# A change to a kernel

A Trainium2 kernel in raw Bass. Each change is traced through the code before it is run; then its result is given, and at the end why.

## The inputs

From the reference program:

~~~python
D_MODEL = 1024
BATCH = 1
SEQ = 256
DEPTH = 2
DEC_BATCH = 1
DEC_SEQ = 64
PAST_LEN = 256
CHUNK = 64
Q_BLOCK = 128
EPS = 1e-6
NEG_INF = -1e30
H_A = 4
DK_A = 32
DV_A = 64
GLA_RANK = 16
GLA_TAU = 16.0
H_D = 4
DK_D = 64
DV_D = 128
H_R = 4
DK_R = 64
DV_R = 64
ROPE_BASE = 10000.0
D_FF = 2816
W_GLA = H_A * DV_A
W_DIFF = H_D * DV_D
W_RET = H_R * DV_R
D_MIX = W_GLA + W_DIFF + W_RET
IN_SPLITS = (GLA_RANK, H_A * DK_A, H_A * DK_A, W_GLA, W_GLA,
             2 * H_D * DK_D, 2 * H_D * DK_D, W_DIFF,
             H_R * DK_R, H_R * DK_R, W_RET, W_RET)
D_IN = 3344
kernel_name = 'hymba_gla_diff_retention_macaron_step'
_drawn_inputs = setup_inputs
def setup_inputs(seed: int = 0) -> dict:
    key = jax.random.key(seed)
    ks = jax.random.split(key, 24)
    f32 = jnp.float32
    def nrm(k, shape, scale):
        return jax.random.normal(k, shape, f32) * scale
    def gain(k, shape):
        return 1.0 + 0.05 * jax.random.normal(k, shape, f32)
    return {
        'x_prompt': nrm(ks[0], (BATCH, SEQ, D_MODEL), 1.0),
        'x_sample': nrm(ks[1], (DEC_BATCH, DEC_SEQ, D_MODEL), 1.0),
        'cache_diff_k': nrm(ks[2], (DEPTH, DEC_BATCH, PAST_LEN, H_D, 2 * DK_D), 1.0),
        'cache_diff_v': nrm(ks[3], (DEPTH, DEC_BATCH, PAST_LEN, H_D, DV_D), 1.0),
        'state_gla': nrm(ks[4], (DEPTH, DEC_BATCH, H_A, DK_A, DV_A), 1.0),
        'state_ret': nrm(ks[5], (DEPTH, DEC_BATCH, H_R, DK_R, DV_R), 1.0),
        'ffn1_norm_pre': gain(ks[6], (DEPTH, D_MODEL)),
        'ffn1_w_up': nrm(ks[7], (DEPTH, D_MODEL, 2 * D_FF), D_MODEL ** -0.5),
        'ffn1_w_down': nrm(ks[8], (DEPTH, D_FF, D_MODEL), D_FF ** -0.5),
        'ffn1_norm_post': gain(ks[9], (DEPTH, D_MODEL)),
        'mix_norm_pre': gain(ks[10], (DEPTH, D_MODEL)),
        'w_in': nrm(ks[11], (DEPTH, D_MODEL, D_IN), D_MODEL ** -0.5),
        'w_gla_a2': nrm(ks[12], (DEPTH, GLA_RANK, H_A * DK_A), GLA_RANK ** -0.5),
        'b_gla_a': nrm(ks[13], (DEPTH, H_A * DK_A), 0.1),
        'gla_norm': gain(ks[14], (DEPTH, H_A, DV_A)),
        'diff_lambda': nrm(ks[15], (DEPTH, 4, DK_D), 0.1),
        'diff_subln': gain(ks[16], (DEPTH, DV_D)),
        'ret_norm': gain(ks[17], (DEPTH, H_R, DV_R)),
        'w_out': nrm(ks[18], (DEPTH, D_MIX, D_MODEL), D_MIX ** -0.5),
        'mix_norm_post': gain(ks[19], (DEPTH, D_MODEL)),
        'ffn2_norm_pre': gain(ks[20], (DEPTH, D_MODEL)),
        'ffn2_w_up': nrm(ks[21], (DEPTH, D_MODEL, 2 * D_FF), D_MODEL ** -0.5),
        'ffn2_w_down': nrm(ks[22], (DEPTH, D_FF, D_MODEL), D_FF ** -0.5),
        'ffn2_norm_post': gain(ks[23], (DEPTH, D_MODEL)),
    }
def setup_inputs(seed=0):
    import zlib
    import numpy as np
    out = dict(_drawn_inputs(seed))
    spreads = {}
    factors = {'diff_lambda': 3.473}
    for name, (base, spread) in spreads.items():
        noise = np.random.default_rng([zlib.crc32(name.encode()), seed]).standard_normal(out[name].shape)
        drawn = base * np.exp(spread * noise) if base else spread * noise
        out[name] = jnp.asarray(drawn.astype(out[name].dtype))
    for name, factor in factors.items():
        out[name] = (out[name] * factor).astype(out[name].dtype)
    return out
~~~

## The kernel

This version passes the check below. Parts that the changes do not touch are left out, as marked.

~~~python
from contextlib import ExitStack
import numpy as np
import concourse.bass as bass
from concourse import mybir
F32 = mybir.dt.float32
F32R = mybir.dt.float32r
U8 = mybir.dt.uint8
ACT = mybir.ActivationFunctionType
ALU = mybir.AluOpType
AX = mybir.AxisListType
P = 128
DEPTH, D, D_FF, D_IN = 2, 1024, 2816, 3344
T_P, T_S, PAST = 256, 64, 256
T = T_P + T_S
KD = D // P
KF = D_FF // P
TOK = (0, 128, 192)
EPS = 1e-6
RANK, H, DK_A, DV_A, DK_D, DV_D, DK_R, DV_R = 16, 4, 32, 64, 64, 128, 64, 64
C_BIAS, C_GLA, C_ATT, C_RET, C_LAM, C_ATT1, C_MAPS = 0, 1, 3, 4, 6, 7, 8
PARAMS = 6 * KD + 9
ROW_B = 6 * 2 * KD
ROW_GLA, ROW_ATT, ROW_RET = ROW_B + 2, ROW_B + 6, ROW_B + 8
ROWS = ROW_B + 12
THIRD = ((0, 8), (8, 15), (15, 22))
N_UP, N_DOWN, N_MIX, N_OUT = 2 * KF, 3 * KD, 27, KD
U_F1, U_MIX = 0, N_UP + N_DOWN
U_OUT = U_MIX + N_MIX
U_F2 = U_OUT + N_OUT
UNITS = U_F2 + N_UP + N_DOWN
SLOTS = 6
X_BANK, Y_BANK = (0, 1, 4, 5, 7, 6), (0, 1, 4, 5, 7, 2)
G_F1, G_MIX = 0, KF + KD
G_OUT = G_MIX + N_MIX
G_F2 = G_OUT + N_OUT
GROUPS = G_F2 + KF + KD
GQ, GK, GV, RQ, RK, RV, GR, RG = 0, 1, 2, 4, 6, 8, 22, 24
DQ, DKK, DV = (10, 13, 16, 19), (11, 14, 17, 20), (12, 15, 18, 21)
NZ = 26
W_IN_TILE = (0, 1, 2, 3, 18, 19, 20, 21, 22, 23, 6, 10, 14, 7, 11, 15, 8, 12, 16, 9, 13, 17, 4, 5, 24, 25)
HEAD_AT = ((0, 2, "head64"), (2, 2, "head64"), (8, 1, "head128"), (9, 1, "head128"), (10, 1, "head128"), (11, 1, "head128"),
           (4, 2, "head64"), (6, 2, "head64"))
HEAD_ORDER = (2, 3, 4, 0, 1, 6, 7, 5)
STAT_HEADS = {"a": (0, 1, 6, 7, 2, 3, 4), "b": (5,)}
STAT_COLS = {"a": (0, 11), "b": (11, 12)}
STAT_BANK = {"a": 3, "b": 6}
LEVELS = (128, 64, 32, 16, 8, 4, 2, 1, 0)
SPLITS = DKK + DV + (GV, GV + 1, RV, RV + 1)
ATT = [(h, b) for h in range(H) for b in range(3)]
KEYS = (1, 2, 3)
BIAS_AT = (0, 128, 384)
OPENING = 4
def tile_steps(v, *cuts):
    at = (0,) + cuts + (KD,)
    return [("part", v, a, b) for a, b in zip(at, at[1:])]
P8 = {v: tile_steps(v, 4) for v in range(OPENING, N_MIX)}
SCHEDULE = (
# ... lines 58 to 147 left out
MILESTONES = milestones()
READER = {"tok": ("act", "tok"), "rot": ("dve", "rot"), "ret_kt": ("act", "ret_kt"), "ketok": ("act", "ketok"), "ret_s": ("dve", "ret_s"),
          "ret_state": ("dve", "ret_state"), "ret_o": ("dve", "ret_o"), "ret_mu": ("dve", "ret_xc")}
SHARED = [(kind, "" if not arg else arg[0]) for kind, *arg in SCHEDULE if kind in READER]
def constants():
    parts, at = [], {}
    def add(name, a):
        at[name] = (sum(x.shape[1] for x in parts), a.shape[1])
        parts.append(a.astype(np.float32))
    r = np.arange(P)
    add("ident", np.eye(P))
    add("ones", np.ones((P, 1)))
    add("eps", np.full((P, 1), EPS))
    lam = 0.8 - 0.6 * np.exp(-0.3 * np.arange(DEPTH))
    add("lam", np.tile(np.concatenate([lam, 1.0 - lam])[None, :], (P, 1)))
    add("mean64", np.kron(np.eye(2), np.ones((64, 64))) / 64.0)
    add("head64", np.kron(np.eye(2), np.ones((64, 1))) / 64.0)
    add("head128", np.ones((P, 1)) / 128.0)
    rot = np.zeros((P, P))
    for g in (0, 64):
        for i in range(32):
            rot[g + 32 + i, g + i] = -1.0
            rot[g + i, g + 32 + i] = 1.0
    add("rot", rot)
# ... lines 172 to 183 left out
    for h in range(H):
# ... lines 185 to 187 left out
        add(f"dec{h}", np.concatenate([diag, samp, diag, np.exp((dt + 128) * lg[h])], axis=1))
    def bias(qp, kp):
        return np.where(kp[None, :] // 64 <= qp[:, None] // 64, -np.abs(qp[:, None] - kp[None, :]), -1e30)
    b2 = bias(PAST + r % 64, np.concatenate([np.arange(PAST), PAST - 64 + r]))
    b2[:, PAST:PAST + 64] = -1e30
    add("bias", np.concatenate([bias(r, r), bias(128 + r, np.arange(256)), b2], axis=1))
    masks = []
    for c in LEVELS[1:]:
        if c:
            m = (r[:, None] // (2 * c) == r[None, :] // (2 * c)) & (r[:, None] % (2 * c) < c) & (r[None, :] % (2 * c) >= c)
        else:
            m = r[:, None] == r[None, :]
        s = m & (r[:, None] >= 64) & (r[None, :] >= 64)
        masks.append(np.concatenate([m, s, m], axis=1))
    return np.concatenate(parts, axis=1), at, np.concatenate(masks, axis=1).astype(np.float32)
def build(nc, ins, outs, table_at):
    ctx = ExitStack()
    with ctx:
        def sb(name, shape, dt=F32):
            return ctx.enter_context(nc.sbuf_tensor(name, shape, dt))
        def sem(name):
            return ctx.enter_context(nc.semaphore(name))
# ... lines 210 to 212 left out
        w_l = [nc.alloc_sbuf_tensor_at(f"w_l{s}", [P, KD * P], F32R, offset=raw0 + s * 4 * KD * P) for s in range(SLOTS)]
        x = sb("x", [P, KD, T])
        y = sb("y", [P, KD, T])
        NCONST = sum(n for _, n in table_at.values())
        FIRST = table_at["rot"][0]
        N_PAR = 16 * 10
        const = sb("const", [P, NCONST])
        mask = sb("mask", [P, 8, 3 * P], U8)
        par = sb("par", [P, DEPTH, PARAMS])
        a2 = sb("a2", [RANK, DEPTH, P])
        lam_e = sb("lam_e", [P, DEPTH * 2])
        gains = [par[:, l, 0:6 * KD].rearrange("p (a k) -> p a k", a=6) for l in range(DEPTH)]
        smalls = [par[:, l, 6 * KD:PARAMS] for l in range(DEPTH)]
        rs = sb("rs", [P, T])
# ... lines 227 to 233 left out
        def placer(start):
            here = [start]
            def place(name, shape, dt=F32):
                size = (1 if dt == U8 else 4) * int(np.prod(shape[1:]))
                t = nc.alloc_sbuf_tensor_at(name, shape, dt, offset=here[0])
                here[0] += (size + 31) // 32 * 32
                return t
            return place, here
        place, here = placer(base)
# ... lines 243 to 245 left out
        place, here = placer(region)
# ... lines 247 to 252 left out
        place, here = placer(region)
# ... lines 254 to 257 left out
        place, here = placer(region)
        z0 = here[0]
# ... lines 260 to 271 left out
        probs = place("probs", [P, 2, 4 * P])
        probs_t = place("probs_t", [P, 3, P])
        kc_t = place("kc_t", [P, H, PAST])
        vc = place("vc", [P, 2, H * P])
        decay = place("decay", [P, T])
        wgt_0 = place("wgt_0", [P, T])
        qk_0 = place("qk_0", [P, 2, T])
        alr = ssum_x
        wgt = [wgt_0, ssum]
        qk_w = [qk_0, sq_2[:, :].rearrange("p (a t) -> p a t", a=2)]
        s0_a = place("s0_a", [P, DV_A])
        s0_r = place("s0_r", [P, 2, DV_R])
        q_s = place("q_s", [P, T_S])
        q_r = place("q_r", [P, 2, T_S])
        st_a = place("st_a", [P, 2, DV_A])
        st_r = place("st_r", [P, 2, 2, DV_R])
        tiny = place("tiny", [P, 32])
        var_h = place("var_h", [P, 3, 12])
        inv_h = place("inv_h", [P, 3, 12])
        assert here[0] <= nc.sbuf_usable_end, (here[0], nc.sbuf_usable_end)
        kc_raw = scores[:, :, :, :].rearrange("p h b c -> p (h b c)")[:, 0:2 * H * P].rearrange("p (i c) -> p i c", i=2)
        ps = ctx.enter_context(nc.psum_tensor("ps", [P, 8, 512], F32))
        ps_g, ps_m = ps[:, 0:4, :], ps[:, 4:8, :]
        ps_stat, ps_rs = ps[:, 6, :], ps[:, 7, :]
        x_out = const[:, table_at["cos"][0]:table_at["cos"][0] + 3 * D].rearrange("p (i c) -> p i c", i=3)
        def half(i, hf):
            return i, slice(hf * 512, hf * 512 + 512)
        def slot(l, u):
            return (l * UNITS + u) % SLOTS
        def C(name):
            a, n = table_at[name]
            return const[:, a:a + n]
        x_loaded = sem("x_loaded")
        par_loaded, lam_loaded = sem("parameters_loaded"), sem("lambda_and_a2_loaded")
        tables_loaded = sem("tables_loaded")
        masks_loaded = sem("masks_loaded")
        masks_cast = sem("masks_cast")
        par_mm = sem("par_mm")
        raw_in = [sem(f"raw_in{s}") for s in range(SLOTS)]
        w_hi, w_lo, w_used = sem("w_hi"), sem("w_lo"), sem("w_used")
        evac = sem("evac")
        x_new = sem("x_new")
# ... lines 314 to 339 left out
        def mark(who, instruction, name):
            reached[who] = reached[who] % len(MILESTONES[who]) + 1
            assert place_of[who][name] == reached[who], (who, name, MILESTONES[who][reached[who] - 1])
            instruction.then_inc(mix[who], 1)
        def after(e, l, who, name):
            e.wait_ge(mix[who], l * len(MILESTONES[who]) + place_of[who][name])
        def then_pass(e):
            e.sem_inc(passed, 1)
# ... lines 348 to 350 left out
        def _(sp):
            def load(l, u, s, src, k):
                sp.wait_ge(w_used, l * UNITS + u + 1)
                sp.dma_start(raw[s][:, 0:k * P].rearrange("p (k c) -> p k c", k=k), src).then_inc(raw_in[s], 16)
            def columns(w, l, c, r0=0, r1=D):
                return w[l, r0:r1, c].rearrange("(k p) c -> p k c", p=P)
            def up_pair(l, u0, w_up, q, i):
                for g in range(2):
                    u = 2 * q + g
                    load(l, 6 * i + (u0 + u), slot(l, u0 + u), columns(w_up, l, bass.ds(3 * P * i + (g * D_FF + q * P), P)), KD)
            def ffn(l, u0, w_up, w_down):
                with sp.Fori(0, KF // 3) as i:
                    for q in range(3):
                        up_pair(l, u0, w_up, q, i)
                up_pair(l, u0, w_up, 0, KF // 3)
                with sp.Fori(0, KD // 2) as i:
                    for b in range(2):
                        for t, (a, z_) in enumerate(THIRD):
                            u = u0 + N_UP + 3 * b + t
                            load(l, 6 * i + u, slot(l, u), columns(w_down, l, bass.ds(2 * P * i + b * P, P), a * P, z_ * P), z_ - a)
            sp.dma_start(x_in[:, 0:2, :], ins["x_prompt"][0].rearrange("(i p) c -> p i c", p=P)).then_inc(x_loaded, 16)
            sp.dma_start(x_in[0:64, 2, :], ins["x_prompt"][0, TOK[2]:T_P, :]).then_inc(x_loaded, 16)
            sp.dma_start(x_in[64:128, 2, :], ins["x_sample"][0]).then_inc(x_loaded, 16)
            for l in range(DEPTH):
                ffn(l, U_F1, ins["ffn1_w_up"], ins["ffn1_w_down"])
# ... lines 376 to 389 left out
        def landed(l, u):
            return 16 * ((l * UNITS + u) // SLOTS + 1)
        @block.gpsimd
        def _(pool):
            def add_y(l, m):
                for k in range(1, KD):
                    pool.wait_ge(y_norm, (l * 3 + m) * KD + k + 1)
                    pool.tensor_tensor(x[:, k, :], x[:, k, :], y[:, k, :], ALU.add).then_inc(x_new, 1)
            def sum_x(l, n):
                for k in range(5, KD):
                    pool.wait_ge(sq_x, (l * 3 + n) * KD + k + 1)
                    if k > 5:
                        pool.wait_ge(x_add, (l * 3 + n) * 2 + k - 5)
                    i = pool.tensor_tensor(ssum_x[:, :], y[:, 4, :] if k == 5 else ssum_x[:, :], y[:, k, :], ALU.add)
                    i.then_inc(x_add if k < KD - 1 else x_sum_hi, 1)
# ... lines 405 to 414 left out
            def qk(l, n):
                cols = slice(0, T_P if LEVELS[n] >= 64 else T)
                after(pool, l, "act", f"weight{n}")
                if n >= 2:
                    after(pool, l, "pe", f"level{n - 2}")
                w = wgt[n % 2][:, cols].rearrange("p (o t) -> p o t", o=1)
                mark("pool", pool.tensor_tensor(qk_w[n % 2][:, :, cols], z[:, GQ:GQ + 2, cols], w.broadcast_to([P, 2, w.shape[2]]),
                                                ALU.mult), f"qk{n}")
            for l in range(DEPTH):
                sum_x(l, 0)
                if l == 0:
                    pool.wait_ge(w_used, SLOTS + 8)
                    then_pass(pool)
                    pool.dma_start(mask_in[:, :], ins["masks"]).then_inc(masks_loaded, 16)
                    pool.wait_ge(masks_loaded, 16)
                    pool.tensor_copy(mask[:, :, :].rearrange("p a b -> p (a b)"), mask_in[:, :]).then_inc(masks_cast, 1)
                pool.wait_ge(masks_cast, 1)
                pool.wait_ge(w_used, SLOTS + l * UNITS + U_MIX)
                then_pass(pool)
                pool.dma_start(kc_raw, ins["cache_diff_k"][bass.ds(l, 1), 0].rearrange("a (i p) h d -> p (a i) (h d)", p=P)
                               ).then_inc(past_in, 16)
# ... lines 436 to 489 left out
        def _(pe):
            pe.sem_inc(w_used, SLOTS)
            def product(out, s, blk, xh, xl, first, last):
                w = slice(blk * P, blk * P + P)
                pe.matmul(out, w_h[s][:, w], xl, start=first, stop=False)
                pe.matmul(out, w_l[s][:, w], xh, start=False, stop=False)
                return pe.matmul(out, w_h[s][:, w], xh, start=False, stop=last)
            def tile_part(s, bank, k0, k1, order=range(KD), xh=xn_h, xl=xn_l):
                for i in range(k0, k1):
                    k = order[i]
                    mm = product(ps[:, bank, 0:T], s, k, xh[:, k, :], xl[:, k, :], i == 0, i == KD - 1)
                if k1 == KD:
                    mm.then_inc(w_used, 1)
            def opening_step(l, u0, n, i, order=range(KD), xh=xn_h, xl=xn_l):
                pe.wait_ge(xn_lo, (l * 4 + n) * KD + i + 1)
                for t in range(OPENING):
                    if i == 0:
                        pe.wait_ge(w_lo, l * UNITS + u0 + t + 1)
                    tile_part(slot(l, u0 + t), t, i, i + 1, order, xh, xl)
            def opening(l, u0, n, norm, m):
                for i in range(KD):
                    opening_step(l, u0, n, i)
                    if i == KD - 2:
                        stat_x(l, norm, m)
                spread(l, norm)
# ... lines 515 to 534 left out
            def spread(l, n):
                pe.wait_ge(inv_out, l * 6 + n + 1)
                for i in range(3):
                    mm = pe.matmul(ps_rs[:, TOK[i]:TOK[i] + P], inv[:, i:i + 1].broadcast_to([P, P]), C("ident"),
                                   start=True, stop=True)
                mm.then_inc(rs_mm, 1)
            def ffn(l, u0, g0, norm, n, m):
                def up_pair(i, q, free):
                    pe.wait_ge(w_lo, 6 * i + (l * UNITS + u0 + 2 * q + 2))
                    if free:
                        pe.wait_ge(evac, 3 * i + (l * GROUPS + g0 + q - 2))
                    for g in range(2):
                        tile_part(slot(l, u0 + 2 * q + g), 2 * q + g, 0, KD)
                opening(l, u0, n, norm, m)
                up_pair(0, 2, False)
                with pe.Fori(1, KF // 3) as i:
                    for q in range(3):
                        up_pair(i, q, True)
                up_pair(KF // 3, 0, True)
                def down_pair(i):
                    for b in range(2):
                        pe.wait_ge(evac, 2 * i + (l * GROUPS + g0 + KF + b - 1))
                        for t, (a, z_) in enumerate(THIRD):
                            u = u0 + N_UP + 3 * b + t
                            pe.wait_ge(w_lo, 6 * i + (l * UNITS + u + 1))
                            pe.wait_ge(hid_lo, (l * 2 + norm // 4) * KF + z_)
                            for k in range(a, z_):
                                mm = product(ps[:, 2 + b, 0:T], slot(l, u), k - a, hid_h[:, k, :], hid_l[:, k, :], k == 0, k == KF - 1)
                            mm.then_inc(w_used, 1)
                with pe.Fori(0, KD // 2 - 1) as i:
                    down_pair(i)
                last = l == DEPTH - 1 and norm == 4
                if last:
                    pe.wait_ge(evac, l * GROUPS + g0 + KF)
                    turned(x, X_BANK, 0, KD, x_turn)
                down_pair(KD // 2 - 1)
                stat_y(l, norm + 1, norm // 2)
                if last:
                    pe.wait_ge(evac, l * GROUPS + g0 + KF + KD - 1)
                    pe.wait_ge(x_turned, 6)
                    turned(y, Y_BANK, 0, KD - 1, y_turn)
                    pe.wait_ge(evac, l * GROUPS + g0 + KF + KD)
                    turned(y, Y_BANK, KD - 1, KD, y_turn)
                else:
                    spread(l, norm + 1)
            def turned(t, banks, k0, k1, done):
                for k in range(k0, k1):
                    for i in range(3):
                        mm = pe.transpose(ps[:, banks[2 * i + k // 4], (k % 4) * P:(k % 4) * P + P], t[:, k, TOK[i]:TOK[i] + P],
                                          C("ident"))
                    if k % 4 == 3:
                        mm.then_inc(done, 1)
# ... lines 587 to 612 left out
            def shared_free(l, kind, n=""):
                i = SHARED.index((kind, n))
                if i:
                    who, name = READER[SHARED[i - 1][0]]
                    after(pe, l, who, f"{name}{SHARED[i - 1][1]}")
                else:
                    pe.wait_ge(evac, l * GROUPS + G_MIX + OPENING)
            def mixer_step(l, kind, n):
# ... lines 621 to 713 left out
                elif kind == "att_s":
                    h, b = ATT[n]
                    keys = KEYS[b] * P
                    pe.wait_ge(evac, l * GROUPS + G_MIX + DKK[h] + 2)
                    after(pe, l, "dve", f"att_max{n - 1}" if n else "gla_o1")
                    if b < 2:
# ... lines 720 to 728 left out
                                               skip_group_check=True)
                    mark("pe", mm, f"att_s{n}")
                elif kind == "att_t":
                    after(pe, l, "dve", f"att_a{n}")
                    after(pe, l, *(("act", f"att_t{n - 1}") if n else ("dve", "gla_o1")))
                    for kt in range(KEYS[ATT[n][1]]):
                        mm = pe.transpose(ps[:, 6, kt * P:(kt + 1) * P], probs[:, n % 2, kt * P:(kt + 1) * P], C("ident"))
                    mark("pe", mm, f"att_t{n}")
                elif kind == "att_o":
                    h, b = ATT[n]
                    after(pe, l, "act", f"att_t{n}")
                    if b == 0:
                        after(pe, l, "act", f"tok{4 + h}")
                        after(pe, l, *(("act", f"att_o{n - 1}") if h else ("dve", "ret_s1")))
                    for kt in range(KEYS[b]):
                        v = vc[:, kt, h * P:(h + 1) * P] if b == 2 and kt < 2 else dv_tok[:, kt, h, :]
                        for m in range(1 if b < 2 else 2):
                            o, a = (ps[:, 7, b * P:(b + 1) * P], probs_t[:, kt, :]) if b < 2 else \
                                   (ps[:, 7, 256:320], probs_t[:, kt, half_rows(m)])
                            mm = pe.matmul(o, v, a, start=b == 0, stop=b < 2 and kt == b or kt == 2 and m == 1, skip_group_check=True)
                    mark("pe", mm, f"att_o{n}")
                elif kind == "stat":
                    after(pe, l, "act", f"squares_{n}")
                    if n == "a":
                        after(pe, l, "act", "tok7")
                    for q in STAT_HEADS[n]:
                        c, w, ind = HEAD_AT[q]
                        for i in range(3):
                            at = 12 * i + c
                            mm = pe.matmul(ps[:, STAT_BANK[n], at:at + w], z[:, q, TOK[i]:TOK[i] + P], C(ind), start=True, stop=True,
                                           skip_group_check=True)
                    mark("pe", mm, f"ms_{n}")
                elif kind == "spread":
                    j = HEAD_ORDER.index(n)
                    c, w, _ = HEAD_AT[n]
                    after(pe, l, "dve", "inv_b" if n == 5 else "inv_a")
                    after(pe, l, "dve", f"head{HEAD_ORDER[j - 2]}" if j >= 2 else "att_max11")
                    m = P // w
                    for i in range(3):
                        for h in range(w):
                            mm = pe.matmul(ps[h * m:h * m + m, 4 + j % 2, TOK[i]:TOK[i] + P],
                                           inv_h[:, i, c + h:c + h + 1].broadcast_to([P, m]), C("ident"), start=True, stop=True)
                    mark("pe", mm, f"spread{n}")
                elif kind == "out":
                    if n == 0:
                        pe.wait_ge(evac, l * GROUPS + G_MIX + N_MIX)
                        after(pe, l, "act", "sqrt_a")
                    opening_step(l, U_OUT, 2, n, HEAD_ORDER, xw_h, xw_l)
            for l in range(DEPTH):
                ffn(l, U_F1, G_F1, 0, 0, 0)
                opening(l, U_MIX, 1, 2, 1)
                pe.wait_ge(tables_loaded, 16)
                for kind, *arg in SCHEDULE:
                    if kind == "part":
                        v, k0, k1 = arg
                        if k0 == 0:
                            pe.wait_ge(w_lo, l * UNITS + U_MIX + v + 1)
                            pe.wait_ge(evac, l * GROUPS + G_MIX + (v - 2 if v >= OPENING + 3 else v - 3))
                        tile_part(slot(l, U_MIX + v), (v - OPENING) % 3, k0, k1)
# ... lines 788 to 797 left out
        def blocks_of(u):
            if U_F1 + N_UP <= u < U_MIX or U_F2 + N_UP <= u < UNITS:
                a, z_ = THIRD[(u - (U_F1 if u < U_MIX else U_F2) - N_UP) % 3]
                return z_ - a
            return KD
        def hi(act, l, u, i=0):
            if u >= UNITS:
                l, u = l + 1, u - UNITS
            if l < DEPTH:
                s, cols = slot(l, u), blocks_of(u) * P
                act.wait_ge(raw_in[s], 16 * i + landed(l, u))
                act.activation(w_h[s][:, 0:cols], raw[s][:, 0:cols], ACT.Copy).then_inc(w_hi, 1)
        def lo(dve, l, u, i=0):
            if u >= UNITS:
                l, u = l + 1, u - UNITS
            if l < DEPTH:
                s, cols = slot(l, u), blocks_of(u) * P
                dve.wait_ge(w_hi, 6 * i + (l * UNITS + u + 1))
                dve.tensor_tensor(w_l[s][:, 0:cols], raw[s][:, 0:cols], w_h[s][:, 0:cols], ALU.subtract).then_inc(w_lo, 1)
        @block.scalar
        def _(act):
            act.dma_start(const[:, 0:FIRST], ins["tables"][:, 0:FIRST]).then_inc(x_loaded, 16)
            norms = ("ffn1_norm_pre", "ffn1_norm_post", "mix_norm_pre", "mix_norm_post", "ffn2_norm_pre", "ffn2_norm_post")
            for n, name in enumerate(norms):
                r = n * DEPTH * KD
                act.dma_start(par_in[r:r + DEPTH * KD, :], ins[name].rearrange("l (k p) -> (l k) p", p=P)).then_inc(par_loaded, 16)
            act.dma_start(par_in[ROW_B:ROW_B + DEPTH, :], ins["b_gla_a"]).then_inc(par_loaded, 16)
            act.dma_start(par_in[ROW_GLA:ROW_GLA + 2 * DEPTH, :], ins["gla_norm"].rearrange("l (j h) v -> (l j) (h v)", j=2)
                          ).then_inc(par_loaded, 16)
            act.dma_start(par_in[ROW_ATT:ROW_ATT + DEPTH, :], ins["diff_subln"]).then_inc(par_loaded, 16)
            act.dma_start(par_in[ROW_RET:ROW_RET + 2 * DEPTH, :], ins["ret_norm"].rearrange("l (j h) v -> (l j) (h v)", j=2)
                          ).then_inc(par_loaded, 16)
            act.dma_start(a2[:, :, :], ins["w_gla_a2"].rearrange("l r c -> r l c")).then_inc(lam_loaded, 16)
            act.dma_start(lam_in[:, :, :, :].rearrange("p l a b -> p (l a b)"),
                          ins["diff_lambda"].rearrange("(o l) a b -> o (l a b)", o=1).broadcast_to([P, DEPTH * 4 * DK_D])
                          ).then_inc(lam_loaded, 16)
            def tile(t, k):
                return t[:, k, :] if isinstance(k, int) else t[:, bass.ds(k, 1), :].rearrange("p a t -> p (a t)")
            def split_hi(l, n, k, src, gain):
                scale = 1.0 if gain is None else gains[l][:, gain, k:k + 1]
                dst = xw_h if gain is None else xn_h
                act.activation(dst[:, k, :], src[:, k, :], ACT.Copy, scale=scale).then_inc(xn_hi, 1)
            def root(l, n, half=False):
                act.wait_ge(ss_mm, l * 6 + n + 1)
                act.activation(var[:, 0:3], ps_stat[:, 0:3], ACT.Sqrt, scale=(4.0 if half else 1.0) / D).then_inc(ss_sqrt, 1)
            def pre(l, n, norm, m, u0):
                def square(k):
                    act.activation(y[:, k, :], x[:, k, :], ACT.Square).then_inc(sq_x, 1)
# ... lines 846 to 855 left out
            def y_tile(l, m, i, phase, bank, b, gain, used):
                act.wait_ge(w_used, used)
                act.wait_ge(y_acc, l * 3 * (KD - 1) + (m + (phase * (KD - 1) + 1)))
                act.activation(sq[b][:, :], ps[:, bank, 0:T], ACT.Square).then_inc(y_sq, 1)
                scale = gains[l][:, gain, m:m + 1] if i is None else gains[l][:, gain, bass.ds(m, 1)]
                act.activation(tile(y, m), ps[:, bank, 0:T], ACT.Copy, scale=scale).then_inc(evac, 1)
            def ffn(l, u0, norm, n):
                f, phase = norm // 4, norm // 2
                pre(l, n, norm, phase, u0)
                act.preload_act_table(ACT.Silu)
                def up_step(i, q, ahead, late):
                    for u in ahead:
                        hi(act, l, u0 + u, i)
                    v = 3 * i + q
                    act.wait_ge(up_mul, v + (l * 2 + f) * KF + 1)
                    act.activation(gate[q][:, :], gate[q][:, :], ACT.Silu).then_inc(silu, 1)
                    for u in late:
                        hi(act, l, u0 + u, i)
                    act.wait_ge(prod, v + (l * 2 + f) * KF + 1)
                    act.activation(tile(hid_h, v), up[q][:, :], ACT.Copy).then_inc(hid_hi, 1)
                up_step(0, 0, (6, 7), ())
                up_step(0, 1, (8,), ())
                up_step(0, 2, (9,), (10,))
                if l == 0 and f == 0:
                    act.dma_start(const[:, FIRST:], ins["tables"][:, FIRST:]).then_inc(tables_loaded, 16)
                with act.Fori(1, KF // 3 - 1) as i:
                    for q in range(3):
                        up_step(i, q, (2 * q + 5,), (2 * q + 6,))
                for v in range(KF - 4, KF):
                    s, u = v % 3, u0 + 2 * v
                    hi(act, l, u + 5)
                    act.wait_ge(up_mul, (l * 2 + f) * KF + v + 1)
                    act.activation(gate[s][:, :], gate[s][:, :], ACT.Silu).then_inc(silu, 1)
                    hi(act, l, u + 6)
                    act.wait_ge(prod, (l * 2 + f) * KF + v + 1)
                    act.activation(hid_h[:, v, :], up[s][:, :], ACT.Copy).then_inc(hid_hi, 1)
                d0 = u0 + N_UP
                with act.Fori(0, KD // 2 - 1) as i:
                    for b in range(2):
                        for t in range(2):
                            hi(act, l, d0 + 3 * b + t + 5, i)
                        y_tile(l, 2 * i + b, i, phase, 2 + b, b, norm + 1, 6 * i + (SLOTS + l * UNITS + d0 + 3 * b + 3))
                        hi(act, l, d0 + 3 * b + 7, i)
                m = KD - 2
                last = l == DEPTH - 1 and f == 1
                if last:
                    for hf in range(2):
                        act.wait_ge(x_turn, hf + 1)
                        for i in range(3):
                            r, c = half(i, hf)
                            act.activation(x_out[:, r, c], ps[:, X_BANK[2 * i + hf], :], ACT.Copy).then_inc(x_turned, 1)
                for t in range(2):
                    hi(act, l, d0 + 3 * m + t + 5)
                y_tile(l, m, None, phase, 2, 0, norm + 1, SLOTS + l * UNITS + d0 + 3 * m + 3)
                for t in range(3):
                    hi(act, l, d0 + 3 * m + t + 7)
                act.preload_act_table(ACT.Sqrt)
                y_tile(l, m + 1, None, phase, 3, 1, norm + 1, SLOTS + l * UNITS + d0 + 3 * m + 6)
                root(l, norm + 1, half=True)
            def mixer_step(l, kind, n):
# ... lines 916 to 962 left out
                    mark("act", i, f"att_e{n}")
                elif kind == "att_t":
                    keys = KEYS[ATT[n][1]]
                    after(act, l, "pe", f"att_t{n}")
                    if n:
                        after(act, l, "pe", f"att_o{n - 1}")
                    mark("act", act.activation(probs_t[:, 0:keys, :], ps[:, 6, 0:keys * P].rearrange("p (k c) -> p k c", c=P),
                                               ACT.Copy), f"att_t{n}")
                elif kind == "att_o":
                    if n % 3 == 2:
                        after(act, l, "pe", f"att_o{n}")
                        mark("act", act.activation(y[:, 2 + n // 3, :], ps[:, 7, 0:T], ACT.Copy), f"att_o{n}")
                elif kind == "squares":
# ... lines 976 to 979 left out
                        act.activation(z[:, 6:8, :], y[:, 6:8, :], ACT.Square)
                        i = act.activation(z[:, 2:5, :], y[:, 2:5, :], ACT.Square)
                    else:
                        i = act.activation(z[:, 5, :], y[:, 5, :], ACT.Square)
                    mark("act", i, f"squares_{n}")
                elif kind == "stat":
                    a, b = STAT_COLS[n]
                    src = ps[:, STAT_BANK[n], 0:36].rearrange("p (i c) -> p i c", i=3)
                    after(act, l, "pe", f"ms_{n}")
                    mark("act", act.activation(var_h[:, :, a:b], src[:, :, a:b], ACT.Sqrt, bias=C("eps")), f"sqrt_{n}")
                elif kind == "gates":
                    act.wait_ge(evac, l * GROUPS + G_MIX + N_MIX)
                    mark("act", act.activation(z[:, GR:GR + 4, :], z[:, GR:GR + 4, :], ACT.Silu), "gates")
                elif kind == "spread":
                    after(act, l, "dve", f"head{n}")
                    split_hi(l, 2, n, y, None)
# ... lines 996 to 1035 left out
        def _(dve):
# ... lines 1037 to 1074 left out
            def tile(t, k):
                return t[:, k, :] if isinstance(k, int) else t[:, bass.ds(k, 1), :].rearrange("p a t -> p (a t)")
            def split_lo(l, n, k, src, gain, at):
                dve.wait_ge(xn_hi, l * 32 + (8 * n + at + 1))
                if gain is None:
                    i = dve.tensor_tensor(xw_l[:, k, :], src[:, k, :], xw_h[:, k, :], ALU.subtract)
                else:
                    i = dve.scalar_tensor_tensor(xn_l[:, k, :], src[:, k, :], gains[l][:, gain, k:k + 1], xn_h[:, k, :],
                                                 ALU.mult, ALU.subtract)
                i.then_inc(xn_lo, 1)
            def root(l, n):
                dve.wait_ge(ss_sqrt, l * 6 + n + 1)
                dve.reciprocal(inv[:, 0:3], var[:, 0:3]).then_inc(inv_out, 1)
                dve.wait_ge(rs_mm, l * 6 + n + 1)
            def add_first(k):
                dve.tensor_tensor(y[:, k, :], y[:, k, :], ps_rs[:, 0:T], ALU.mult).then_inc(y_norm, 1)
# ... lines 1091 to 1102 left out
            def sum_x(l, m):
                dve.wait_ge(sq_x, (l * 3 + m) * KD + 4)
                dve.scalar_tensor_tensor(ssum[:, :], y[:, 0, :], D * EPS / P, y[:, 1, :], ALU.add, ALU.add)
                dve.drain()
                dve.tensor_tensor(ssum[:, :], ssum[:, :], y[:, 2, :], ALU.add)
                dve.drain()
                dve.tensor_tensor(ssum[:, :], ssum[:, :], y[:, 3, :], ALU.add).then_inc(x_sum_lo, 1)
            def spread_in(l, norm):
                root(l, norm)
                dve.tensor_copy(rs[:, :], ps_rs[:, 0:T])
                dve.drain()
            def begin(l, n, norm, m, u0, update):
                post(l, n, norm, update)
                sum_x(l, m)
                if l == 0 and m == 0:
                    lambda_sums()
                for v in (4, 5):
                    lo(dve, l, u0 + v)
                spread_in(l, norm)
            def add_square(l, m, phase, b):
                dve.drain()
                dve.wait_ge(y_sq, l * 3 * KD + (m + (phase * KD + 1)))
                dve.tensor_tensor(ssum[:, :], ssum[:, :], sq[b][:, :], ALU.add).then_inc(y_acc, 1)
            def ffn(l, u0, g0, norm):
                f, phase = norm // 4, norm // 2
                def up_step(i, q, ahead, late):
                    v = 3 * i + q
                    dve.wait_ge(w_used, 6 * i + (SLOTS + l * UNITS + u0 + 2 * q + 2))
                    dve.tensor_tensor(gate[q][:, :], ps[:, 2 * q, 0:T], rs[:, :], ALU.mult).then_inc(up_mul, 1)
                    dve.tensor_tensor(up[q][:, :], ps[:, 2 * q + 1, 0:T], rs[:, :], ALU.mult).then_inc(evac, 1)
                    for u in ahead:
                        lo(dve, l, u0 + u, i)
                    dve.drain()
                    dve.wait_ge(silu, v + (l * 2 + f) * KF + 1)
                    dve.tensor_tensor(up[q][:, :], up[q][:, :], gate[q][:, :], ALU.mult).then_inc(prod, 1)
                    for u in late:
                        lo(dve, l, u0 + u, i)
                    dve.wait_ge(hid_hi, v + (l * 2 + f) * KF + 1)
                    dve.tensor_tensor(tile(hid_l, v), up[q][:, :], tile(hid_h, v), ALU.subtract).then_inc(hid_lo, 1)
                up_step(0, 0, (6, 7), ())
                up_step(0, 1, (8,), ())
                up_step(0, 2, (9,), (10,))
                with dve.Fori(1, KF // 3 - 1) as i:
                    for q in range(3):
                        up_step(i, q, (2 * q + 5,), (2 * q + 6,))
                for v in range(KF - 4, KF):
                    s, u = v % 3, u0 + 2 * v
                    dve.wait_ge(w_used, SLOTS + l * UNITS + u + 2)
                    dve.tensor_tensor(gate[s][:, :], ps[:, 2 * s, 0:T], rs[:, :], ALU.mult).then_inc(up_mul, 1)
                    dve.tensor_tensor(up[s][:, :], ps[:, 2 * s + 1, 0:T], rs[:, :], ALU.mult).then_inc(evac, 1)
                    lo(dve, l, u + 5)
                    dve.drain()
                    dve.wait_ge(silu, (l * 2 + f) * KF + v + 1)
                    dve.tensor_tensor(up[s][:, :], up[s][:, :], gate[s][:, :], ALU.mult).then_inc(prod, 1)
                    lo(dve, l, u + 6)
                    dve.wait_ge(hid_hi, (l * 2 + f) * KF + v + 1)
                    dve.tensor_tensor(hid_l[:, v, :], up[s][:, :], hid_h[:, v, :], ALU.subtract).then_inc(hid_lo, 1)
                dve.memset(ssum[:, :], D * EPS / P)
                d0 = u0 + N_UP
                with dve.Fori(0, KD // 2 - 1) as i:
                    for b in range(2):
                        for t in range(2):
                            lo(dve, l, d0 + 3 * b + t + 5, i)
                        add_square(l, 2 * i + b, phase, b)
                        lo(dve, l, d0 + 3 * b + 7, i)
                m = KD - 2
                for t in range(2):
                    lo(dve, l, d0 + 3 * m + t + 5)
                add_square(l, m, phase, 0)
                for t in range(3):
                    lo(dve, l, d0 + 3 * m + t + 7)
                if l == DEPTH - 1 and f == 1:
                    rows_out(l, norm + 1)
                else:
                    root(l, norm + 1)
                    dve.wait_ge(evac, l * GROUPS + g0 + KF + KD)
            def rows_out(l, n):
                dve.wait_ge(ss_sqrt, l * 6 + n + 1)
                dve.reciprocal(inv[:, 0:3], var[:, 0:3]).then_inc(inv_out, 1)
                dve.drain()
                dve.wait_ge(x_turned, 6)
# ... lines 1184 to 1189 left out
            def mixer_step(l, kind, n):
# ... lines 1191 to 1303 left out
                    mark("dve", dve.tensor_copy(y[:, 6 + n, :], bank3[:, 0:T]), f"ret_o{n}")
                elif kind == "ret_mu":
                    dve.drain()
                    after(dve, l, "pe", f"ret_mu{n}")
                    mark("dve", dve.tensor_tensor(y[:, 6 + n, :], y[:, 6 + n, :], bank3[:, 0:T], ALU.subtract), f"ret_xc{n}")
                elif kind == "stat":
                    a, b = STAT_COLS[n]
                    after(dve, l, "act", f"sqrt_{n}")
                    mark("dve", dve.reciprocal(inv_h[:, :, a:b], var_h[:, :, a:b]), f"inv_{n}")
                elif kind == "spread":
                    gains_at = (C_GLA, C_GLA + 1, C_ATT1, C_ATT1, C_ATT1, C_ATT1, C_RET, C_RET + 1)
                    after(dve, l, "pe", f"spread{n}")
                    if n == 5:
                        after(dve, l, "act", "att_o11")
                    i = dve.scalar_tensor_tensor(y[:, n, :], y[:, n, :], smalls[l][:, gains_at[n]:gains_at[n] + 1],
# ... lines 1319 to 1329 left out
            for l in range(DEPTH):
# ... lines 1331 to 1333 left out
                if l == 0:
                    lambda_final()
                    dve.wait_ge(masks_cast, 1)
                    then_pass(dve)
                    dve.wait_ge(tables_loaded, 16)
                def z_tile(v):
                    src = ps[:, v if v < OPENING else (v - OPENING) % 3, 0:T]
                    scale = DK_A ** -0.5 if v - 1 == GQ else 0.125 if v - 1 in DQ + (RK, RK + 1) else None
                    dve.wait_ge(w_used, SLOTS + l * UNITS + U_MIX + v + 1)
                    if v == 0:
                        dve.tensor_tensor(alr[0:RANK, :], src[0:RANK, :], rs[0:RANK, :], ALU.mult).then_inc(evac, 1)
                    elif scale is None:
                        dve.tensor_tensor(z[:, v - 1, :], src, rs[:, :], ALU.mult).then_inc(evac, 1)
                    else:
                        dve.scalar_tensor_tensor(z[:, v - 1, :], src, scale, rs[:, :], ALU.mult, ALU.mult).then_inc(evac, 1)
                for v in range(OPENING):
                    z_tile(v)
# ... lines 1351 to 1374 left out
_INS = ["x_prompt", "x_sample", "cache_diff_k", "cache_diff_v", "state_gla", "state_ret",
# ... lines 1376 to 1378 left out
_OUTS = {
# ... lines 1380 to 1385 left out
def kernel(**inputs):
# ... lines 1387 to 1391 left out
    tables, table_at, masks = constants()
    arrays, ins, outs = {}, {}, {}
    for name in _INS + ["tables", "masks"]:
        a = _np.ascontiguousarray(tables if name == "tables" else masks if name == "masks" else inputs[name])
        arrays[f"in_{name}_dram"] = a
        ins[name] = nc.dram_tensor(f"in_{name}_dram", a.shape, _mybir.dt.from_np(a.dtype), kind="ExternalInput").ap()
    for name, shape in _OUTS.items():
        outs[name] = nc.dram_tensor(f"out_{name}_dram", shape, F32, kind="ExternalOutput").ap()
# ... lines 1400 to 1403 left out
~~~

## The check

Each version is built for the chip and then run in the instruction-level simulator with its race detector on. The run must end, and the outputs must be finite and agree with the reference within bounds. A version can fail by a data race, a semaphore race, a deadlock, NaN or inf, wrong values, a read of memory that it has not written, or a refusal by the build. The simulator fills memory that was never written with NaN and refuses most reads of bytes that still belong to an earlier tile. The race detector takes semaphore waits and drains, with what follows from them, as order. Queue order serves between TensorE's matmuls and transposes, except in the row-tile case below; on another engine it does not order a compute instruction's write after an earlier compute instruction's read, whatever the distance. It also counts as data races, when nothing orders them, two engines on one PSUM bank and 32-partition quadrant, reads included; two matmuls from different row tiles of one tiling mode into one bank and quadrant; and two Pool instructions in which different Q7 cores both read or both write the same 16 partitions, the cores being counted from each operand's start partition. A wait on an engine's compute instruction covers its earlier compute instructions. Most reads of SBUF or PSUM bytes last written under another tensor's name are refused, padding included.

## Change 1, to the kernel above

~~~diff
--- before.py
+++ after.py
@@ -38,11 +38,9 @@
 DQ, DKK, DV = (10, 13, 16, 19), (11, 14, 17, 20), (12, 15, 18, 21)
 NZ = 26
 W_IN_TILE = (0, 1, 2, 3, 18, 19, 20, 21, 22, 23, 6, 10, 14, 7, 11, 15, 8, 12, 16, 9, 13, 17, 4, 5, 24, 25)
-HEAD_AT = ((0, 2, "head64"), (2, 2, "head64"), (8, 1, "head128"), (9, 1, "head128"), (10, 1, "head128"), (11, 1, "head128"),
-           (4, 2, "head64"), (6, 2, "head64"))
+HEAD_AT = ((0, 2), (2, 2), (8, 1), (9, 1), (10, 1), (11, 1), (4, 2), (6, 2))
 HEAD_ORDER = (2, 3, 4, 0, 1, 6, 7, 5)
 STAT_HEADS = {"a": (0, 1, 6, 7, 2, 3, 4), "b": (5,)}
-STAT_COLS = {"a": (0, 11), "b": (11, 12)}
 STAT_BANK = {"a": 3, "b": 6}
 LEVELS = (128, 64, 32, 16, 8, 4, 2, 1, 0)
 SPLITS = DKK + DV + (GV, GV + 1, RV, RV + 1)
@@ -160,9 +158,8 @@
     add("eps", np.full((P, 1), EPS))
     lam = 0.8 - 0.6 * np.exp(-0.3 * np.arange(DEPTH))
     add("lam", np.tile(np.concatenate([lam, 1.0 - lam])[None, :], (P, 1)))
+    add("pad", np.zeros((P, 2)))
     add("mean64", np.kron(np.eye(2), np.ones((64, 64))) / 64.0)
-    add("head64", np.kron(np.eye(2), np.ones((64, 1))) / 64.0)
-    add("head128", np.ones((P, 1)) / 128.0)
     rot = np.zeros((P, P))
     for g in (0, 64):
         for i in range(32):
@@ -191,6 +188,17 @@
     b2 = bias(PAST + r % 64, np.concatenate([np.arange(PAST), PAST - 64 + r]))
     b2[:, PAST:PAST + 64] = -1e30
     add("bias", np.concatenate([bias(r, r), bias(128 + r, np.arange(256)), b2], axis=1))
+    mean, pick = np.zeros((P, 8, 44)), np.zeros((P, 8, P))
+    for q, (c, w) in enumerate(HEAD_AT):
+        for h in range(w):
+            rows = slice(h * P // w, (h + 1) * P // w)
+            for g in (0, 32):
+                mean[rows, q, g + c + h] = w / P
+                pick[g + c + h, q, rows] = 1.0
+    fold = (r[:, None] % 64 == np.arange(64)[None, :]).astype(np.float32)
+    add("mean", mean.reshape(P, -1))
+    add("fold", fold)
+    add("pick", pick.reshape(P, -1))
     masks = []
     for c in LEVELS[1:]:
         if c:
@@ -216,7 +224,9 @@
         NCONST = sum(n for _, n in table_at.values())
         FIRST = table_at["rot"][0]
         N_PAR = 16 * 10
+        const0 = (nc.sbuf_base + 31) // 32 * 32
         const = sb("const", [P, NCONST])
+        pick = nc.alloc_sbuf_tensor_at("pick", [P, 8, P], F32R, offset=const0 + 4 * table_at["pick"][0])
         mask = sb("mask", [P, 8, 3 * P], U8)
         par = sb("par", [P, DEPTH, PARAMS])
         a2 = sb("a2", [RANK, DEPTH, P])
@@ -275,6 +285,7 @@
         vc = place("vc", [P, 2, H * P])
         decay = place("decay", [P, T])
         wgt_0 = place("wgt_0", [P, T])
+        qk_at = here[0]
         qk_0 = place("qk_0", [P, 2, T])
         alr = ssum_x
         wgt = [wgt_0, ssum]
@@ -286,8 +297,11 @@
         st_a = place("st_a", [P, 2, DV_A])
         st_r = place("st_r", [P, 2, 2, DV_R])
         tiny = place("tiny", [P, 32])
-        var_h = place("var_h", [P, 3, 12])
-        inv_h = place("inv_h", [P, 3, 12])
+        root_h = {"a": z[0:64, DQ[2], :], "b": decay[0:64, :]}
+        inv_h = {"a": z[0:64, DKK[2], :], "b": wgt_0[0:64, :]}
+        inv_2 = {"a": nc.alloc_sbuf_tensor_at("inv_2a", [P, T], F32R, offset=z0 + 4 * DV[2] * T),
+                 "b": nc.alloc_sbuf_tensor_at("inv_2b", [P, T], F32R, offset=qk_at)}
+        print("free", nc.sbuf_usable_end - here[0])
         assert here[0] <= nc.sbuf_usable_end, (here[0], nc.sbuf_usable_end)
         kc_raw = scores[:, :, :, :].rearrange("p h b c -> p (h b c)")[:, 0:2 * H * P].rearrange("p (i c) -> p i c", i=2)
         ps = ctx.enter_context(nc.psum_tensor("ps", [P, 8, 512], F32))
@@ -732,7 +746,11 @@
                     after(pe, l, "dve", f"att_a{n}")
                     after(pe, l, *(("act", f"att_t{n - 1}") if n else ("dve", "gla_o1")))
                     for kt in range(KEYS[ATT[n][1]]):
-                        mm = pe.transpose(ps[:, 6, kt * P:(kt + 1) * P], probs[:, n % 2, kt * P:(kt + 1) * P], C("ident"))
+                        p = probs[:, n % 2, kt * P:(kt + 1) * P]
+                        if ATT[n][1] < 2:
+                            mm = pe.transpose(ps[:, 6, kt * P:(kt + 1) * P], p, C("ident"))
+                        else:
+                            mm = pe.matmul(ps[:, 6, kt * P:kt * P + T_S], p, C("fold"), start=True, stop=True)
                     mark("pe", mm, f"att_t{n}")
                 elif kind == "att_o":
                     h, b = ATT[n]
@@ -742,32 +760,22 @@
                         after(pe, l, *(("act", f"att_o{n - 1}") if h else ("dve", "ret_s1")))
                     for kt in range(KEYS[b]):
                         v = vc[:, kt, h * P:(h + 1) * P] if b == 2 and kt < 2 else dv_tok[:, kt, h, :]
-                        for m in range(1 if b < 2 else 2):
-                            o, a = (ps[:, 7, b * P:(b + 1) * P], probs_t[:, kt, :]) if b < 2 else \
-                                   (ps[:, 7, 256:320], probs_t[:, kt, half_rows(m)])
-                            mm = pe.matmul(o, v, a, start=b == 0, stop=b < 2 and kt == b or kt == 2 and m == 1, skip_group_check=True)
+                        o, w = (slice(b * P, (b + 1) * P), P) if b < 2 else (slice(T_P, T), T_S)
+                        mm = pe.matmul(ps[:, 7, o], v, probs_t[:, kt, 0:w], start=b == 0, stop=kt == b, skip_group_check=True)
                     mark("pe", mm, f"att_o{n}")
                 elif kind == "stat":
                     after(pe, l, "act", f"squares_{n}")
                     if n == "a":
                         after(pe, l, "act", "tok7")
                     for q in STAT_HEADS[n]:
-                        c, w, ind = HEAD_AT[q]
-                        for i in range(3):
-                            at = 12 * i + c
-                            mm = pe.matmul(ps[:, STAT_BANK[n], at:at + w], z[:, q, TOK[i]:TOK[i] + P], C(ind), start=True, stop=True,
-                                           skip_group_check=True)
+                        mm = pe.matmul(ps[0:44, STAT_BANK[n], 0:T], C("mean")[:, 44 * q:44 * q + 44], z[:, q, :],
+                                       start=q == STAT_HEADS[n][0], stop=q == STAT_HEADS[n][-1])
                     mark("pe", mm, f"ms_{n}")
                 elif kind == "spread":
                     j = HEAD_ORDER.index(n)
-                    c, w, _ = HEAD_AT[n]
                     after(pe, l, "dve", "inv_b" if n == 5 else "inv_a")
                     after(pe, l, "dve", f"head{HEAD_ORDER[j - 2]}" if j >= 2 else "att_max11")
-                    m = P // w
-                    for i in range(3):
-                        for h in range(w):
-                            mm = pe.matmul(ps[h * m:h * m + m, 4 + j % 2, TOK[i]:TOK[i] + P],
-                                           inv_h[:, i, c + h:c + h + 1].broadcast_to([P, m]), C("ident"), start=True, stop=True)
+                    mm = pe.matmul(ps[:, 4 + j % 2, 0:T], pick[0:44, n, :], inv_2["b" if n == 5 else "a"][0:44, :], start=True, stop=True)
                     mark("pe", mm, f"spread{n}")
                 elif kind == "out":
                     if n == 0:
@@ -966,7 +974,8 @@
                     after(act, l, "pe", f"att_t{n}")
                     if n:
                         after(act, l, "pe", f"att_o{n - 1}")
-                    mark("act", act.activation(probs_t[:, 0:keys, :], ps[:, 6, 0:keys * P].rearrange("p (k c) -> p k c", c=P),
+                    w = P if ATT[n][1] < 2 else T_S
+                    mark("act", act.activation(probs_t[:, 0:keys, 0:w], ps[:, 6, 0:keys * P].rearrange("p (k c) -> p k c", c=P)[:, :, 0:w],
                                                ACT.Copy), f"att_t{n}")
                 elif kind == "att_o":
                     if n % 3 == 2:
@@ -983,10 +992,8 @@
                         i = act.activation(z[:, 5, :], y[:, 5, :], ACT.Square)
                     mark("act", i, f"squares_{n}")
                 elif kind == "stat":
-                    a, b = STAT_COLS[n]
-                    src = ps[:, STAT_BANK[n], 0:36].rearrange("p (i c) -> p i c", i=3)
                     after(act, l, "pe", f"ms_{n}")
-                    mark("act", act.activation(var_h[:, :, a:b], src[:, :, a:b], ACT.Sqrt, bias=C("eps")), f"sqrt_{n}")
+                    mark("act", act.activation(root_h[n][0:44, :], ps[0:44, STAT_BANK[n], 0:T], ACT.Sqrt, bias=C("eps")[0:44, :]), f"sqrt_{n}")
                 elif kind == "gates":
                     act.wait_ge(evac, l * GROUPS + G_MIX + N_MIX)
                     mark("act", act.activation(z[:, GR:GR + 4, :], z[:, GR:GR + 4, :], ACT.Silu), "gates")
@@ -1307,9 +1314,12 @@
                     after(dve, l, "pe", f"ret_mu{n}")
                     mark("dve", dve.tensor_tensor(y[:, 6 + n, :], y[:, 6 + n, :], bank3[:, 0:T], ALU.subtract), f"ret_xc{n}")
                 elif kind == "stat":
-                    a, b = STAT_COLS[n]
                     after(dve, l, "act", f"sqrt_{n}")
-                    mark("dve", dve.reciprocal(inv_h[:, :, a:b], var_h[:, :, a:b]), f"inv_{n}")
+                    dve.reciprocal(inv_h[n][0:44, :], root_h[n][0:44, :])
+                    dve.drain()
+                    dve.tensor_copy(inv_2[n][0:44, :], inv_h[n][0:44, :])
+                    dve.drain()
+                    mark("dve", dve.tensor_tensor(inv_2[n][32:44, :], inv_h[n][32:44, :], inv_2[n][32:44, :], ALU.subtract), f"inv_{n}")
                 elif kind == "spread":
                     gains_at = (C_GLA, C_GLA + 1, C_ATT1, C_ATT1, C_ATT1, C_ATT1, C_RET, C_RET + 1)
                     after(dve, l, "pe", f"spread{n}")
~~~

### Trace

1. The hunks in order.
 - `HEAD_AT` drops its indicator name and `STAT_COLS` goes.
 - `constants` drops `head64` and `head128`. It adds `pad` (2 columns), `mean` (8·44 = 352), `fold` (64) and `pick` (8·128 = 1024).
 - `build` computes `const0` and allocates a second tensor `pick`, F32R, inside the bytes of `const`.
 - `qk_at` records the offset of `qk_0`.
 - `var_h` and `inv_h` as placed tiles go. `root_h` and `inv_h` become views of `z`, `decay` and `wgt_0`; `inv_2a` and `inv_2b` are new F32R tensors over `z` tile 18 and over `qk_0`.
 - PE `att_t` uses `fold` for b = 2, and `att_o` has one matmul per kt.
 - PE `stat` accumulates to 44 rows in bank 3 or 6. `spread` becomes one matmul from `pick` and `inv_2`.
 - ACT `att_t` copies 64 columns for b = 2; ACT `stat` writes `root_h`.
 - DVE `stat` becomes reciprocal, copy, subtract, with two drains.

2. `HEAD_AT` users: the printed ones are `stat` and `spread` on PE, plus the new loop in `constants`, which unpacks `(c, w)`. With q = 0, c = 0, w = 2: rows 0:64 get mean 2/128 = 1/64 at columns 0 and 32, and rows 64:128 get it at columns 1 and 33. For q = 2, c = 8, w = 1: 1/128 over all rows, at columns 8 and 40. The last index is 32 + 11 = 43, so 44 columns suffice. Scaling matches the removed indicators.

3. Table layout: `ident` 128, `ones` 1, `eps` 1 and `lam` 4 give 134, and `pad` brings `mean64` to column 136, which is 544 bytes, a multiple of 32. `FIRST` is the start of `rot`, so `mean`, `fold` and `pick` arrive with `const[:, FIRST:]`, counted by `tables_loaded`. PE waits `pe.wait_ge(tables_loaded, 16)` before the schedule. Arrival time is settled by that wait.

4. Space: `const` grows by 2 + 352 + 64 + 1024 − 3 = 1439 columns, 5756 bytes. `var_h` and `inv_h` release 2·160 = 320 bytes. The total cannot be formed because the placements are partly left out, so no claim of overflow follows.

5. Folded attention: `probs` for b = 2 holds query rows 0:64 and 64:128 for the two maps. `matmul(..., p, C("fold"))` gives out[key, t] = p[t, key] + p[64 + t, key]. The removed code instead added two `att_o` matmuls, over `half_rows(0)` and `half_rows(1)`. The sums agree, and both fold operands are F32.

6. Does `att_o` keep its accumulation? Bank 7 opens with b = 0, kt = 0, `start=True`, which clears the bank's bits. b = 1 writes columns 128:256 with `start=False`: kt = 0 overwrites and kt = 1 adds. b = 2 writes columns 256:320 for kt = 0, 1, 2 and stops at kt = 2. This is the first idiom for groups sharing a bank in the Trainium skill's "PSUM — Partial Sum Buffer". ACT copies only `[:, :, 0:w]`, so with w = 64 it reads only the three written 64-column pieces. Closed.

7. `stat` on PE: for "a", order 0, 1, 6, 7, 2, 3, 4 starts at q = 0 and stops at q = 4; each output is 44 by 320, within one 512-column bank. Rows without a head get exact zeros, so ACT gives sqrt(EPS), about 1e-3, and the reciprocal is about 1e3: finite. For "b" only q = 5 contributes; the other rows meet zeros in `pick`. No NaN arises here.

8. DVE split: the reciprocal writes `inv_h[n][0:44]`, a drain follows, the copy rounds to `inv_2`, a drain follows, then `inv_2[32:44]` becomes `inv_h − inv_2`. The two drains order both dependencies, and rows 32:44 all start in quadrant 1. `pick` has ones in rows c + h and 32 + c + h, so the product restores high plus low. `mark` on the last instruction covers the copy as an earlier one on its engine.

9. Reused regions: `root_h["a"]` is z tile DQ[2] = 16, `inv_h["a"]` z tile 17, `inv_2a` z tile 18. Those tiles belong to attention head 2. Whether every reader has finished by `stat a` depends on `SCHEDULE` and on `mixer_step` lines left out, likewise for `decay`, `wgt_0` and `qk_0`. No race can be asserted from the printed lines.

10. Names of the F32R operands in `spread`: `pe.matmul(ps[:, 4 + j % 2, 0:T], pick[0:44, n, :], inv_2[...][0:44, :], ...)`. `inv_2a` and `inv_2b` are written under their own names by `dve.tensor_copy(inv_2[n][0:44, :], ...)` before `inv_a` or `inv_b`. For "a", rows 0:44 are all written, so that operand is sound.

11. Who writes `pick` under its own name? The declaration is `nc.alloc_sbuf_tensor_at("pick", [P, 8, P], F32R, offset=const0 + 4 * table_at["pick"][0])`, a separate tensor from `const`. The only printed writer of those bytes is `act.dma_start(const[:, FIRST:], ins["tables"][:, FIRST:])`, under the name `const`. The diff adds no copy or DMA with `pick` as destination, and the name did not exist before as a tensor, so an unchanged hidden line cannot write it. The bytes hold correct values, but the check refuses most reads of bytes last written under another tensor's name.

12. First trip: `HEAD_ORDER[0]` is n = 2, so the first spread reads `pick[0:44, 2, :]` after `inv_a` and `att_max11`, in layer 0. The aliased `w_l` tiles differ from this case: their `lo` writes them as `w_l` before PE reads them as `w_l`. If `const0` missed the true base, the read would still be of bytes not written as `pick`. Nothing closes the suspicion.

13. Weighing: the tile reuse of step 9 is only possible trouble. The `pick` read is certain on every schedule, at layer 0's first spread. A builder objection to an F32R operand filled from an F32 table is conceivable, but no printed line shows it. The forecast is a refused read of `pick`, whose bytes were last written as `const`.

Verdict before the run: it reads memory that it has not written, or goes out of bounds (chance of passing: 14 in 100).

### Result

The version read memory that it had not written, or went out of bounds.

~~~text
RuntimeError: Attempt to read data for sbuf tensor pick_55 (id: 27) accessed memory that's potentially conflicting with
  - const (line 215, 
~~~

## Trying a fix

Step 11 names the fault: `pick_55` is the F32R tensor `pick`, and `const` is the name under which the table DMA filled its bytes. The message is cut after "line 215,". A rounding write under `pick` is needed, and DVE already waits on `tables_loaded`.

~~~diff
--- before.py
+++ after.py
@@ -1347,4 +1347,5 @@
                     then_pass(dve)
                     dve.wait_ge(tables_loaded, 16)
+                    dve.tensor_copy(pick[:, :, :], C("pick").rearrange("p (a b) -> p a b", a=8))
                 def z_tile(v):
                     src = ps[:, v if v < OPENING else (v - OPENING) % 3, 0:T]
~~~

The copy follows the table DMA and gives all 1024 columns the name `pick`; 0 and 1 survive rounding. PE's wait for `inv_a` covers it as an earlier DVE instruction. It takes no space and changes no count. Remaining risks are a `const0` that misses the real base, `x_out` reaching into these bytes, and a race over the reused `z`, `decay` or `qk_0` bytes that the refused read hid. A pass is more likely than not. Chance of passing: 77 in 100.

The patched version passed the check.

The run confirms that a write under `pick` was missing; it was not run on a chip. If `const0` is the base of `const`, the copy lands on its own bytes, which hold zeros and ones, so the program computes the same and mostly the check is quieted. "A rounding write" asks for more than the message: it wants a write under that name. The change is kept whole, for one more DVE copy; rows 0:44 would have done.

## Why change 1 failed

The check refuses most reads of bytes last written under another tensor's name. That rule comes from the check and the message, not from a skill page. Before the change the spread matmuls read `C("ident")` and `inv_h`, each under the name that wrote it.

Only the checker likely objects. `pe.wait_ge(tables_loaded, 16)` already ordered the load, and the table holds zeros and ones, if `const0` is the real base of `const`. Not run on a chip.

The trace in hindsight. The forecast was right, by the real cause. Steps 11 and 12 decided it and hold.

Recounted: 2 + 352 + 64 + 1024 − 3 = 1439 columns, 5756 bytes, against 320 released; `mean64` at column 136, byte 544; last row 32 + 11 = 43.

Step 9 rested on left-out lines, and so did step 12's "aliased `w_l` tiles", since `raw0` is not printed. The patched version keeps the step 9 reuse of `z`, `decay`, `wgt_0` and `qk_0`, and the check accepts it. It also closes step 4's space doubt. Step 13's doubt over an F32R operand filled from an F32 table is closed for the route taken, a DVE copy from `const` to `pick`.

To carry over. When a change lays a new tensor, such as an F32R view, over bytes of an existing one, find the last write of those bytes before each read: for most reads it has to be under the name that the read uses. A correct wait on the old tensor's load does not satisfy this check.
